# A change to a kernel

A Trainium2 kernel in raw Bass. Each change is traced through the code before it is run; then its result is given, and at the end why.

## The inputs

From the reference program:

~~~python
D_MODEL = 1024
BATCH = 1
SEQ = 512
DEPTH = 1
GRID_W = 64
CTX_LEN = 256
GLA_HEADS = 4
GLA_DK = 64
GLA_DV = 128
GLA_KEY = GLA_HEADS * GLA_DK
GLA_VAL = GLA_HEADS * GLA_DV
GLA_RANK = 16
GLA_CHUNK = 64
GATE_NORMALIZER = 16.0
POOL_WINDOWS = (2, 4, 8, 16)
POOL_GROUPS = 4
POOL_CH = 128
POOL_WIDTH = POOL_GROUPS * POOL_CH
N_BRANCHES = 2
N_EXPERTS = 16
D_EXPERT = 1024
EC_CAPACITY = 2
EPS = 1e-6
CTX_COLS = (GLA_KEY, GLA_VAL, GLA_RANK, GLA_RANK)
N_CTX_COLS = GLA_KEY + GLA_VAL + 2 * GLA_RANK
ALL_COLS = (N_CTX_COLS, GLA_KEY, GLA_VAL, POOL_WIDTH, N_BRANCHES * D_MODEL)
D_IN = N_CTX_COLS + GLA_KEY + GLA_VAL + POOL_WIDTH + N_BRANCHES * D_MODEL
DEPTH_2 = 2
HEAD_DIM = 64
ROPE_THETA = 10000.0
NORM_EPS = 1e-6
QUERY_BLOCK = 128
N_MEM = 256
SWA_HEADS = 8
SWA_KV_HEADS = 2
SWA_WINDOW = 128
NSA_HEADS = 8
NSA_KV_GROUPS = 2
NSA_CMP_BLOCK = 32
NSA_CMP_STRIDE = 16
NSA_SEL_BLOCK = 64
NSA_N_SEL = 16
NSA_WINDOW = 512
NSA_FORCE_BONUS = 1e4
MLA_HEADS = 8
N_BRANCH = 3
def setup_inputs(seed=0):
    out = dict(first_inputs(seed))
    for name, value in second_inputs(seed + 1).items():
        if name != "x":
            out[name + "_2"] = value
    return out
def setup_inputs(seed=0):
    import zlib
    import numpy as np
    out = dict(_drawn_inputs(seed))
    spreads = {}
    factors = {'ctx': 2.72,
     'c_ctx': 3.761,
     'norm1_g': 6.382,
     'norm2_g': 7.023,
     'b_decay': 6.935,
     'gla_norm_g': 8.0,
     'swa_sinks_2': 5.187,
     'nsa_pe_k_2': 8.0,
     'nsa_pe_v_2': 2.712,
     'mla_q_norm_2': 4.65,
     'mla_kv_norm_2': 2.802,
     'norm_xattn_2': 3.425}
    for name, (base, spread) in spreads.items():
        noise = np.random.default_rng([zlib.crc32(name.encode()), seed]).standard_normal(out[name].shape)
        drawn = base * np.exp(spread * noise) if base else spread * noise
        out[name] = jnp.asarray(drawn.astype(out[name].dtype))
    for name, factor in factors.items():
        out[name] = (out[name] * factor).astype(out[name].dtype)
    return out
~~~

## The kernel

This version passes the check below. Parts that the changes do not touch are left out, as marked.

~~~python
from collections import namedtuple
from contextlib import ExitStack
import concourse.bass as bass
from concourse import mybir
import numpy as np
F32 = mybir.dt.float32
I32 = mybir.dt.int32
U32 = mybir.dt.uint32
ALU = mybir.AluOpType
ACT = mybir.ActivationFunctionType
AX = mybir.AxisListType
P = 128
T, D, CTX, MEM = 512, 1024, 256, 256
# ... lines 14 to 19 left out
HEADS, HD = 8, 64
NCMP = (T - 32) // 16 + 1
CB = 32
# ... lines 23 to 28 left out
RING = 8
# ... lines 30 to 39 left out
SLOTS_ONE, SLOTS_EXPERT, SLOTS_LAYER = slots_of(TILES_ONE), TILES_EXPERT // SLOT, slots_of(TILES_LAYER)
SLOTS_MEM = TILES_MEM // SLOT
MEM_PAIRS = (1, 2, 3, 4)
EXPERT = [entry for pair in range(E // 2) for step in range(6)
# ... lines 44 to 49 left out
def ring_places():
    first = [(SLOTS_ONE + i) % RING for i in range(RING)]
# ... lines 52 to 55 left out
    last, before, count, used = {}, [], [], {}
    for s, p in enumerate(place):
        before.append(last.get(p))
        last[p] = s
# ... lines 60 to 63 left out
def numbered(stages):
    first, n = {}, 0
    for name, count in stages:
        first[name] = n
# ... lines 68 to 104 left out
    for key, nk in ([(("m", 0), KD), ("rms_2", KD), ("rms_f1", KD)]
                    + [((name, l), nk) for l in range(LAYERS)
                       for name, nk in (("mix", KD), ("q", 3), ("kv", 2), ("x", KD), ("f", KD))
                       if l or name != "mix"]
                    + [("final", KD)]):
# ... lines 110 to 114 left out
    at, n = {}, 0
    for name, width in parts:
        at[name] = (n, width)
# ... lines 118 to 141 left out
    add = np.full((TT, P, CB), MASKED / 10, np.float32)
# ... lines 143 to 153 left out
    same = (r[:, None] // CHUNK) == (r[None, :] // CHUNK)
# ... lines 155 to 170 left out
def two_blocks(nc, stream, xT_d, ctxT_d, memT_d, pos_d, cst_d, cs1_d, cse_d, inv_d, pr1_d, pr2_d, out_d):
    ctx = ExitStack()
    with ctx:
# ... lines 174 to 188 left out
        bank = ctx.enter_context(nc.psum_tensor("bank", [P, 8, 512], F32))
# ... lines 190 to 237 left out
        first_parts = Parts(
            xfold=[four(a) for a in (sq[:, :, :].rearrange("p b t -> p (b t)"), oT_tail,
# ... lines 240 to 270 left out
        more = arena[:, ARENA - MORE * SLOT * P:ARENA].rearrange("p (s c) -> p s c", s=MORE)
# ... lines 272 to 277 left out
        Q = carve(4096, "p (m t) -> p m t", m=8)
# ... lines 279 to 285 left out
        probs = carve(3 * 2 * T, "p (b g n) -> p b g n", b=3, g=2)
# ... lines 287 to 292 left out
        cmpb = [carve(32 * NCMP, "p (m g c) -> p m g c", m=16, g=2),
                probs.rearrange("p b g n -> p (b g n)")[:, 0:32 * NCMP].rearrange("p (m g c) -> p m g c", m=16, g=2)]
        cmp_hid = carve(2 * CB, "p (g c) -> p g c", g=2)
        cmp_hid4 = carve(8 * CB, "p (g t c) -> p g t c", g=2, t=4)
        shifted = [K[:, 2:4, :], K[:, 4:6, :]]
        kcmp = carve(CB)
        vcmp = carve(4 * P, "p (t d) -> p t d", t=4)
        nbias = carve(4 * 8, "p (b n) -> p b n", b=4)
        den = carve(4 * 8, "p (b n) -> p b n", b=4)
        rden = carve(4 * 8, "p (b n) -> p b n", b=4)
        xfold = [lat[:, 2 * i:2 * i + 2, :].rearrange("p m t -> p (m t)") for i in range(3)] + [carve(4 * H2)]
        xfold = [a.rearrange("p (k t) -> p k t", k=4) for a in xfold]
        pflat = probs.rearrange("p b g n -> p (b g n)")
# ... lines 306 to 312 left out
        yfold = [a.rearrange("p m t -> p (m t)").rearrange("p (k t) -> p k t", k=4)
                 for a in (K[:, 0:2, :], K[:, 2:4, :], Q[:, 0:2, :], Q[:, 2:4, :])]
        out_sums = [a.rearrange("p (g n) -> p g n", g=2) for a in (V[:, 0:1024], V[:, 1024:2048])]
        out_sums += [rot, pflat[:, 0:1024].rearrange("p (g n) -> p g n", g=2)]
        parts = [first_parts, Parts(xfold, gate_sums, branch_sums, branch4, ofold, oq, yfold, out_sums)]
# ... lines 318 to 320 left out
        cosR, sinR = probs[:, 0, 0, :], probs[:, 0, 1, :]
# ... lines 322 to 336 left out
        def c_(name):
            o, w = CST[name]
            return cst[:, o:o + w]
        def p1(name, i=None):
            o, w = PR1[name]
            return pr1[:, o:o + w] if i is None else pr1[:, o + i:o + i + 1]
        def p2(name, i=None):
            o, w = PR2[name]
            return pr2[:, o:o + w] if i is None else pr2[:, o + i:o + i + 1]
# ... lines 346 to 397 left out
        scored, biased, exped, scaled = sem("scored"), sem("biased"), sem("exped"), sem("scaled")
# ... lines 399 to 424 left out
        out_ready = sem("out_ready")
        class Numbers:
            def __init__(self, first, made_sem, taken_sem, base, shift=0, fixed=None):
                self.first, self.made_sem, self.taken_sem = first, made_sem, taken_sem
                self.base, self.shift, self.fixed = base, shift, fixed or {}
            def no(self, name, t=0):
                return self.first[name] + t
            def bank(self, n):
                return bank[:, self.fixed.get(n, BANK0 + (self.base + n + self.shift) % BANKS), :]
            def wait_made(self, eng, n):
                eng.wait_ge(self.made_sem, self.base + n + 1)
            def wait_taken(self, eng, n):
# ... lines 437 to 451 stand in the diff
                k0 = max(0, qt - 1)
                for t in range(4):
                    pair(0, qt, P * (qt + 1 - k0), "window",
                         [[(Q[r, t, now], K[r, 0, P * k0:P * (qt + 1)]) for r in half]],
                         [[vtok[:, j, r] for j in range(k0, qt + 1)] for r in half],
                         [(r, slice(P * t, P * t + P)) for r in half], sink=t, end=t == 3)
            for qt in reversed(range(TT)):
# ... lines 459 to 467 stand in the diff
                    compressed()
                for t in range(4):
                    for branch in (1, 2):
                        pair(1, qt, P * (qt + 1), "causal",
                             [[(Q[r, 4 + t, now], K[r, branch - 1, 0:P * (qt + 1)]) for r in half]],
# ... lines 473 to 497 stand in the diff
        UNITS = units()
        N_UNITS = len(UNITS)
        SECTION = [[u for u in UNITS if u["sec"] == s] for s in range(4)]
        kv_d = [nc.dram_tensor(f"memory_kv{l}", (P, 2048), F32, kind="Internal").ap() for l in range(LAYERS)]
        block = ctx.enter_context(nc.Block())
        @block.sync
        def _(sp):
            def wait_free(s):
                if s < SLOTS_ONE:
                    sp.wait_ge(slot_read, s + 1)
                    return
                if s >= LAYER_AT[0]:
                    sp.wait_ge(slot_read, s + 1 - 6 * (E // 2) - SLOTS_MEM)
                    return
                kind, q, k = EXPERT[s - SLOTS_ONE]
                if kind == "memory":
# ... lines 514 to 516 left out
                else:
                    pair, step = divmod(q, 6)
                    sp.wait_ge((gate_made, up_made, gate_made, up_made, y_made, y_made)[step],
                               2 * pair + (0, 0, 1, 1, 0, 1)[step] + 1)
            for s in range(SLOTS):
                if BEFORE[s] is not None:
# ... lines 523 to 527 left out
        def _(pe):
# ... lines 529 to 567 left out
            def gemm(n, rhs, nk, width=T, m=P, normed=None):
                b = begin(n)
                for k in range(nk):
                    if normed is not None:
# ... lines 572 to 588 left out
            def ms_sum(key, width=T):
# ... lines 590 to 594 left out
                mm(bank[:, MS_BANK, 0:width], c_("ones"), sq[:, 0, 0:width], True, False, free=False)
                pe.wait_ge(squared, sq0 + nk)
                mm(bank[:, MS_BANK, 0:width], c_("ones"), sq[:, 1, 0:width], False, True).then_inc(ms_made, 1)
            def product(b, lhs, rhs, count, first, told, after=None):
                for k in range(count):
                    ins = mm(b[:, 0:H2], lhs(k), rhs(k), first and k == 0, k == count - 1, loose=True)
                    if after is not None:
                        after(k)
                ins.then_inc(told, 1)
# ... lines 604 to 613 left out
            def merge(e):
                xfold, gate_sums, branch_sums, _, ofold, oq, _, _ = parts[min(e, 1)]
                for i in range(4):
# ... lines 617 to 638 left out
                    product(bank[:, 1, :], sums(1), lambda k: xfold[1][:, k, :], 4, True, mprod_made)
                    if e == 0 and i == 0:
                        pe.wait_ge(o_made, 3)
                    product(bank[:, 2, :], sums(0), lambda k: xfold[0][:, k, :], 4, True, mprod_made)
# ... lines 643 to 660 left out
                    product(bank[:, 1, :], sums(2), lambda k: xfold[2][:, k, :], 4, False, mprod_made)
# ... lines 662 to 673 left out
                    product(bank[:, 1, :], tiles(1, 1), lambda k: xfold[3][:, k, :], 4, False, mprod_made)
# ... lines 675 to 901 left out
            def part(n, ks):
# ... lines 903 to 932 left out
            def intra(s):
                pr, m = s // 4, s % 4
                pe.wait_ge(masked, s + 1)
                for dr in range(2):
                    for i in range(2):
                        hh = 2 * pr + i
# ... lines 939 to 951 left out
            def head_sum(hh):
                if hh:
                    pe.wait_ge(rstd_o, hh)
                pe.wait_ge(o_squared, hh + 1)
                mm(bank[:, MS_BANK, :], c_("ones"), osq[:, hh, :], True, True).then_inc(o_summed, 1)
# ... lines 957 to 1049 left out
            def square_sum(t):
                pe.wait_ge(both_squared, t + 1)
                mm(bank[:, 0, :], c_("ones"), sq[:, t % 2, :], t == 0, t == KD - 1, free=False).then_inc(both_summed, 1)
            def both(b, lhs, told):
                for k in range(8):
# ... lines 1055 to 1057 left out
                    ins.then_inc(slot_read if k < 7 else told, 1)
# ... lines 1059 to 1116 left out
            for l in range(LAYERS):
# ... lines 1118 to 1256 left out
                def mla_taken(kind, i):
                    N[0].wait_taken(pe, no("mla", MLA[kind, i]))
# ... lines 1259 to 1302 left out
            ms_sum("final")
        @block.scalar
        def _(act):
# ... lines 1306 to 1308 left out
            def norm_squares(key, src, width=T, ready=None, tiles=None):
                i, sq0, add0, nk = NORMS[key]
                for k in range(nk) if tiles is None else tiles:
                    if ready is not None:
# ... lines 1313 to 1316 left out
            def norm_root(key, slot_, features, width=T):
                i = NORMS[key][0]
                act.wait_ge(ms_made, i + 1)
                act.activation(rstd[:, slot_, 0:width], bank[:, MS_BANK, 0:width], ACT.Ln, bias=c_("eps"),
                               scale=1.0 / features)
                act.drain()
                act.activation(rstd[:, slot_, 0:width], rstd[:, slot_, 0:width], ACT.Exp, scale=-0.5
# ... lines 1324 to 1330 left out
            act.activation(gboth, gboth, ACT.Exp, scale=0.5).then_inc(gain_made, 1)
# ... lines 1332 to 1335 left out
            for i, (src, width) in enumerate(((x, T), (hc, CTX))):
# ... lines 1337 to 1345 left out
                act.activation(rstd[:, i, 0:width], bank[:, 3 + i, 0:width], ACT.Ln, bias=c_("eps"), scale=1.0 / D)
                act.drain()
                act.activation(rstd[:, i, 0:width], rstd[:, i, 0:width], ACT.Exp, scale=-0.5).then_inc(rstd_made, 1)
# ... lines 1349 to 1356 left out
            for d in range(4):
# ... lines 1358 to 1360 left out
                act.activation(las[:, 1, :], las[:, 1, :], ACT.Exp, scale=-1.0)
                act.drain()
                act.activation(las[:, 1, :], las[:, 1, :], ACT.Ln, bias=1.0).then_inc(la_log, 1)
# ... lines 1364 to 1367 left out
                act.activation(kd, las[:, 2, :], ACT.Exp, scale=-s).then_inc(expo_kd, 1)
                act.activation(decay[:, d, :], las[:, 0, :].rearrange("p (c t) -> p c t", c=12)[:, :, 63 if d < 2 else 0],
                               ACT.Exp, scale=s)
                if d == 0:
                    N.wait_made(act, n1("v", 1))
                act.activation(qe[:, d, :], las[:, 0, CTX:], ACT.Exp, scale=s)
                act.activation(qm[:, d, :], las[:, 1, CTX:], ACT.Exp, scale=s)
                act.activation(km[:, d, :], las[:, 1, CTX:], ACT.Exp, scale=-s).then_inc(expo_out, 1)
# ... lines 1376 to 1380 left out
            for hh in range(4):
                N.wait_taken(act, n1(f"g{hh}"))
                act.activation(gT[:, hh, :], gT[:, hh, :], ACT.Silu).then_inc(g_silu, 1)
                act.wait_ge(heads_done, hh + 1)
                act.activation(osq[:, hh, :], bank[:, hh, :], ACT.Square).then_inc(o_squared, 1)
                act.wait_ge(o_summed, hh + 1)
                if hh >= 2:
                    act.wait_ge(o_made, hh - 1)
                act.activation(rstd[:, hh % 2, :], bank[:, MS_BANK, :], ACT.Ln, bias=c_("eps"), scale=1.0 / DV)
                act.drain()
                act.activation(rstd[:, hh % 2, :], rstd[:, hh % 2, :], ACT.Exp, scale=-0.5).then_inc(rstd_o, 1)
            pool_gate(7, sig[:, 1, :])
            def gates(N, name, count, func, first, between=None):
                for t in range(first, count):
                    if t == 2 and between is not None:
# ... lines 1396 to 1400 left out
            def merge_gates(e, between=None):
                for i in range(4):
# ... lines 1403 to 1414 left out
                    if between is not None:
# ... lines 1416 to 1433 left out
            act.activation(aff[:, 1, :, :], aff[:, 0, :, :], ACT.Exp).then_inc(affe, 1)
# ... lines 1435 to 1493 left out
            act.activation(rstd[:, 0, :], bank[:, 0, :], ACT.Ln, bias=c_("eps2"), scale=1.0 / D)
            act.drain()
            act.activation(rstd[:, 0, :], rstd[:, 0, :], ACT.Exp, scale=-0.5).then_inc(both_root, 1)
            for l in range(LAYERS):
                N = Numbers(LAYS[l][0], made2, taken2, LAY_BASE[l], LAY_SHIFT[l], LAY_FIXED)
                no = N.no
                ub = l * N_UNITS
                def attend(sec, between=None):
                    us = SECTION[sec]
                    for s in range(len(us) + 3):
                        if s < len(us):
                            u = us[s]
                            n = ub + u["n"]
                            act.wait_ge(biased, n + 1)
                            if u["kind"] == "cmp":
                                p = probs[:, n % 3, :, 0:4 * CB]
                                act.activation(p, p, ACT.Exp).then_inc(exped, 1)
                            else:
# ... lines 1512 to 1521 stand in the diff
                            n = ub + u["n"]
                            act.wait_ge(turned, n + 1)
                            if n >= 2:
                                act.wait_ge(pv_made, n - 1)
                            act.activation(probsT[:, n % 2, :, 0:P * u["nb"]], bank[:, 4:6, 0:P * u["nb"]], ACT.Copy
                                           ).then_inc(turned_out, 1)
                        if s >= 3 and us[s - 3]["end"]:
                            u = us[s - 3]
                            qt = u["qt"]
                            act.wait_ge(pv_made, ub + u["n"] + 1)
                            act.activation(OT[:, :, P * qt:P * qt + P],
                                           bank[:, 6 + u["og"] % 2, :].rearrange("p (k t) -> p k t", k=4), ACT.Copy
                                           ).then_inc(o_out, 1)
                        if between is not None:
# ... lines 1536 to 1541 left out
                def rotated(name, j, quarters, told=True):
# ... lines 1543 to 1549 left out
                    if told:
# ... lines 1551 to 1570 left out
                act.activation(cmp_hid4[64:P, :, :, 0:NCMP], bank[:, 0, :][64:P, 0:2 * NCMP]
                               .rearrange("p (g t c) -> p g t c", g=2, t=1).to_broadcast([64, 2, 4, NCMP]), ACT.Silu)
# ... lines 1573 to 1612 left out
            norm_squares("final", lambda k: x[:, k, :], ready=lambda k: act.wait_ge(x_made, LAYERS * KD + k + 1))
            norm_root("final", 0, D)
# ... lines 1615 to 1619 left out
        def _(pool):
# ... lines 1621 to 1624 left out
            for g, w in enumerate(WINDOWS):
# ... lines 1626 to 1668 left out
        def _(dve):
# ... lines 1670 to 1672 left out
            def take(N, n, out, src=None, m=P, width=512):
                N.wait_made(dve, n)
                dve.tensor_copy(out, N.bank(n)[0:m, 0:width] if src is None else src).then_inc(N.taken_sem, 1)
            def norm(src, dst, gain, slot_, nk, width=T, shift=None, inc=None):
                for k in range(nk):
                    ins = dve.scalar_tensor_tensor(out=dst(k), in0=src(k), scalar=gain(k), in1=rstd[:, slot_, 0:width],
                                                   op0=ALU.mult, op1=ALU.mult)
                    if shift is None and inc is not None:
                        ins.then_inc(inc, 1)
                if shift is not None:
                    dr()
                    for k in range(nk):
                        ins = dve.tensor_scalar(dst(k), dst(k), shift(k), None, ALU.add)
                        if inc is not None:
# ... lines 1687 to 1698 left out
            def modulations(i, turned_):
                return dve.tensor_tensor(mods[:, 16 * i:16 * i + 16, :].rearrange("p (j q) c -> p j q c", j=4),
                                         turned_.rearrange("p (q j r) -> p j q r", q=4, j=4)[:, :, :, 0:2],
                                         p1("ada_b")[:, 16 * i:16 * i + 16].rearrange("p (j q c) -> p j q c", j=4, c=1)
                                         .to_broadcast([P, 4, 4, 2]), ALU.add)
# ... lines 1704 to 1736 left out
            def chain_a(d):
                if d >= 1:
                    dve.wait_ge(expo_out, d)
                for i, (o, w) in enumerate(((CTX, T), (0, CTX))):
# ... lines 1741 to 1745 left out
            def chain_b(d):
# ... lines 1747 to 1754 left out
                if d >= 2:
                    dve.tensor_tensor(las[:, 1, :], las[:, 2, :], las[:, 0, :], ALU.subtract)
                    dr()
                    dve.tensor_tensor(ch(las[:, 1, :]), ch(las[:, 1, :]),
                                      ch(las[:, 0, :])[:, :, 63:64].to_broadcast([P, 12, CHUNK]), ALU.add)
# ... lines 1760 to 1762 left out
                mid, last = (31, 63) if d < 2 else (32, 0)
# ... lines 1764 to 1782 left out
            def pool_merge(t, gate):
# ... lines 1784 to 1786 left out
                dve.tensor_tensor(y[:, t, :], gate, N.bank(n), ALU.mult).then_inc(taken1, 2)
# ... lines 1788 to 1837 left out
            def head_out(hh):
                dve.wait_ge(rstd_o, hh + 1)
# ... lines 1840 to 1842 left out
                dve.wait_ge(g_silu, hh + 1)
                dve.tensor_tensor(oT[:, hh, :], oT[:, hh, :], gT[:, hh, :], ALU.mult).then_inc(o_made, 1)
# ... lines 1845 to 1847 left out
            def fold(out, b11, b12, b21, b22, told):
# ... lines 1849 to 1853 left out
                dve.tensor_tensor(out(3), b21, out(1), ALU.subtract).then_inc(told, 1)
            def fold_input(step, xfold):
                (b11, b12), (b21, b22) = [[hq[:, u, :, v, :] for v in range(2)] for u in range(2)]
                if step in (2, 3):
                    dr()
                return dve.tensor_tensor(xfold[(0, 2, 1, 3)[step]], (b12, b22, b22, b21)[step],
                                         (b11, b12, xfold[0], xfold[1])[step], ALU.subtract)
# ... lines 1861 to 1914 left out
            def merge_pairs(e):
                first, last, e2 = e in (1, 4), e in (0, 3, 6), e // 3
# ... lines 1917 to 1988 left out
            def out_round(e2, r):
# ... lines 1990 to 2003 left out
                for g in range(2):
                    dve.wait_ge(oprod_made, 14 * q + g + 1)
                    if e2 == 0:
                        for u in range(2):
                            t = 4 * r + 2 * u + g
                            ins = dve.scalar_tensor_tensor(out=xo_[:, r, u, g, :, :],
                                                           in0=bank[:, one[g], 0:H2].rearrange("p (v t) -> p v t", v=1)
                                                           .to_broadcast([P, 2, H2]), scalar=mods[:, 16 + t, 0:1],
                                                           in1=xo_[:, r, u, g, :, :], op0=ALU.mult, op1=ALU.add)
                    else:
                        ins = dve.tensor_tensor(xo_[:, r, :, g, :, :], xo_[:, r, :, g, :, :],
                                                bank[:, one[g], 0:H2].rearrange("p (u v t) -> p u v t", u=1, v=1)
                                                .to_broadcast([P, 2, 2, H2]), ALU.add)
# ... lines 2017 to 2038 left out
            for s in range(8):
# ... lines 2040 to 2052 left out
                if s == 2:
                    fold_input(0, first_parts.xfold)
                if s == 3:
                    fold_input(2, first_parts.xfold).then_inc(xfold_early, 1)
# ... lines 2057 to 2065 left out
            fold_input(1, first_parts.xfold)
            fold_input(3, first_parts.xfold).then_inc(xfold_made, 1)
# ... lines 2068 to 2080 left out
            dve.tensor_reduce(stat[:, 0, :], lg, AX.X, ALU.max)
            dr()
            dve.tensor_tensor(aff[:, 0, :, :], lg, stat[:, 0, :].rearrange("p (m o) -> p m o", o=1)
                              .to_broadcast([P, TT, E]), ALU.subtract).then_inc(taken1, 1)
            dr().then_inc(affx, 1)
            dve.wait_ge(affe, 1)
            dve.tensor_reduce(stat[:, 1, :], aff[:, 1, :, :], AX.X, ALU.add)
            dr()
            dve.reciprocal(stat[:, 1, :], stat[:, 1, :])
            dr()
            dve.tensor_tensor(aff[:, 2, :, :], aff[:, 1, :, :], stat[:, 1, :].rearrange("p (m o) -> p m o", o=1)
                              .to_broadcast([P, TT, E]), ALU.mult).then_inc(aff_made, 1)
# ... lines 2093 to 2114 left out
            for m in range(TT):
                dve.tensor_tensor(selx[:, m, :, :],
                                  slot_tok[:, m, :].rearrange("p (e c) -> p e c", c=1).to_broadcast([P, E, CAP]),
                                  ce_("iota").rearrange("p (e c) -> p e c", e=1).to_broadcast([P, E, CAP]),
# ... lines 2119 to 2128 left out
            def angles(i):
                s_, c_t, f, sg_ = ((h[:, 1, :], h[:, 0, :], "freq", "sign"),
                                   (h[:, 3, :], h[:, 2, :], "freqM", "signM"))[i]
                dve.tensor_scalar(s_, posf, c_(f), None, ALU.mult)
# ... lines 2133 to 2142 left out
                dve.tensor_scalar(s_, s_, c_(sg_), None, ALU.mult)
# ... lines 2144 to 2187 left out
            for l in range(LAYERS):
# ... lines 2189 to 2193 left out
                def turned_tile(name, j, out, cos_, sin_, factor=1.0, low=0, raw=None):
# ... lines 2195 to 2197 left out
                    if raw is not None:
                        dve.tensor_scalar(raw, N.bank(n), factor, None, ALU.mult)
                    first = turn1 if low == 0 else out
                    dve.scalar_tensor_tensor(out=first, in0=N.bank(n), scalar=factor, in1=cos_, op0=ALU.mult, op1=ALU.mult)
# ... lines 2202 to 2204 left out
                    dve.tensor_tensor(out[low:P, :], first[low:P, :], turn2[low:P, :], ALU.add).then_inc(taken2, 1)
                    dr()
                def attend(sec, between=None):
                    us = SECTION[sec]
                    def told(ins):
                        ins.then_inc(stat_made, 1)
                        stats[0] += 1
                        dve.wait_ge(stat_made, stats[0])
                    for s in range(len(us) + 1):
                        if s < len(us):
                            u = us[s]
                            n, nk = ub + u["n"], u["nk"]
                            S = bank[:, 2 * (n % 2):2 * (n % 2) + 2, :]
                            dve.wait_ge(scored, n + 1)
                            if u["kind"] == "cmp":
                                if n >= 3:
                                    dve.wait_ge(turned, n - 2)
                                o = CB * u["qt"]
                                S4 = S[:, :, 0:nk].rearrange("p g (t c) -> p g t c", t=4)
                                dve.tensor_tensor(S4, S4, c_("cmp_add")[:, o:o + CB]
                                                  .rearrange("p (g t c) -> p g t c", g=1, t=1)
                                                  .to_broadcast([P, 2, 4, CB]), ALU.add)
                                dr()
                                nb8 = nbias[:, n % 4, :].rearrange("p (g t) -> p g t", g=2)
                                told(dve.tensor_reduce(nb8, S4, AX.X, ALU.max, negate=True))
                                dve.tensor_tensor(probs[:, n % 3, :, 0:nk].rearrange("p g (t c) -> p g t c", t=4), S4,
                                                  nb8.rearrange("p g (t c) -> p g t c", c=1).to_broadcast([P, 2, 4, CB]),
                                                  ALU.add).then_inc(biased, 1)
                            else:
                                w = nk
                                if u["kind"] == "window":
                                    o = CST["causal"][0] + P - nk
                                    dve.tensor_tensor(S[:, :, 0:nk], S[:, :, 0:nk],
# ... lines 2238 to 2254 stand in the diff
                            dve.wait_ge(exped, n + 1)
                            if u["kind"] == "cmp":
                                p4 = probs[:, n % 3, :, 0:4 * CB].rearrange("p g (t c) -> p g t c", t=4)
                                r8 = rden[:, n % 4, :].rearrange("p (g t) -> p g t", g=2)
                                told(dve.tensor_reduce(den[:, n % 4, :].rearrange("p (g t) -> p g t", g=2), p4, AX.X, ALU.add))
                                told(dve.reciprocal(rden[:, n % 4, :], den[:, n % 4, :]))
                                told(dve.tensor_tensor(rden[:, n % 4, :], rden[:, n % 4, :],
                                                       sgate[:, u["qt"], :].rearrange("p (h b) -> p h b", b=3)[:, :, 0],
                                                       ALU.mult))
# ... lines 2264 to 2277 stand in the diff
                            between(s)
                dve.wait_ge(loaded_pr2, l * 16 + 16)
                dve.memset(cmp_hid, 0.0)
                dve.memset(cmp_hid4, 0.0)
                dve.memset(vcmp, 0.0)
                if l:
                    wait_root("mix")
                else:
                    dve.wait_ge(both_root, 1)
                root = rstd[:, 0, :]
                mix_gain = gmix0 if l == 0 else p2("norm_mix")
                dve.tensor_tensor(cosR, cosT, root, ALU.mult)
                dve.tensor_tensor(sinR, sinT, root, ALU.mult)
                dr()
                for j in range(5):
                    if j == 1:
                        norm(lambda k: x[:, k, :], lambda k: h[:, k, :], lambda k: mix_gain[:, k:k + 1], 0, KD, inc=h_made)
                    turned_tile("a_fm", j, Q[:, j, :] if j < 4 else K[:, 0, :], cosR, sinR, HD ** -0.5 if j < 4 else 1.0)
                    if j >= 3:
                        for step in (2 * j - 6, 2 * j - 5):
                            ins = fold_input(step, xfold)
# ... lines 2299 to 2314 left out
                def blocks(i, name):
                    for g in range(2):
                        src = shifted[i][:, g, :]
                        win = bass.AP(tensor=src.tensor, offset=src.offset, ap=[list(src.ap[0]), [2, 16], [16, NCMP]])
                        ins = dve.tensor_tensor(cmpb[i][:, :, g, :], win, p2(name).rearrange("p (m o) -> p m o", o=1)
                                                .to_broadcast([P, 16, NCMP]), ALU.add)
# ... lines 2321 to 2323 left out
                def b_tile(name, j):
                    i = (2 * int(name[-1]) + j + 4) % 6
                    turned_tile(name, j, Q[:, 4 + i, :] if i < 4 else K[:, i - 4, :], cosT, sinT,
                                HD ** -0.5 if i < 4 else 1.0, raw=Q[:, i, :] if i < 4 else None)
# ... lines 2328 to 2332 left out
                dve.tensor_copy(kcmp, bank[:, 1, 0:CB])
                dve.wait_ge(cmp_made, 2 * l + 2)
                for t in range(4):
                    r = slice(CB * t, CB * t + CB)
# ... lines 2337 to 2339 left out
                def b_between(s):
# ... lines 2341 to 2343 left out
                    if s == 4:
                        dve.wait_ge(rot_made, l * N_ROT + at + 1)
                        dve.tensor_scalar(Q[:, i, :], N.bank(n), HD ** -0.5, None, ALU.mult)
                        dve.scalar_tensor_tensor(out=turn1, in0=N.bank(n), scalar=HD ** -0.5, in1=cosT,
                                                 op0=ALU.mult, op1=ALU.mult)
                    if s == 5:
# ... lines 2350 to 2352 left out
                        dve.tensor_tensor(Q[:, 4 + i, :], turn1, turn2, ALU.add).then_inc(taken2, 1)
# ... lines 2354 to 2372 left out
                def mla_take(kind, i):
                    n = no("mla", MLA[kind, i])
                    if kind == "key":
                        take(N, n, K[:, i, :])
                        return
                    if kind == "value":
# ... lines 2379 to 2381 left out
                    if kind == "nope":
                        dve.tensor_scalar(Q[:, i, :], N.bank(n), MLA_D ** -0.5, None, ALU.mult).then_inc(taken2, 1)
                    elif kind == "rope":
                        dve.scalar_tensor_tensor(out=Q[:, 4 + i, :], in0=N.bank(n), scalar=MLA_D ** -0.5, in1=cosM,
                                                 op0=ALU.mult, op1=ALU.mult).then_inc(taken2, 1)
                    else:
                        dve.scalar_tensor_tensor(out=turn2, in0=N.bank(n), scalar=MLA_D ** -0.5, in1=sinM,
                                                 op0=ALU.mult, op1=ALU.mult)
                        dr()
                        dve.tensor_tensor(Q[:, 4 + i, :], Q[:, 4 + i, :], turn2, ALU.add).then_inc(taken2, 1)
                        dr()
                for tile in MLA_TILES[0:10]:
                    mla_take(*tile)
                def mla_between(s):
# ... lines 2396 to 2404 stand in the diff
                merge_pairs(3 + 3 * l)
                out_round(1 + l, 0)
                out_round(1 + l, 1)
                def residual(name, tell=False, gain_=None):
                    for t in range(8):
                        n = no(name, t)
                        N.wait_made(dve, n)
                        dve.tensor_tensor(x[:, t, :], N.bank(n), x[:, t, :], ALU.add).then_inc(taken2, 1)
                        if tell:
                            dr().then_inc(x_made, 1)
                        if gain_ is not None:
                            scaled_input(t, gain_)
                wait_root("x")
                for j in range(4):
                    N.wait_made(dve, no("xq", j))
                    dve.scalar_tensor_tensor(out=Q[:, j, :], in0=N.bank(no("xq", j)), scalar=P ** -0.5, in1=rstd[:, 0, :],
# ... lines 2421 to 2451 left out
                def down_sum(p, chunks):
                    s0 = FF_AT[l] + 2 * NFF + 6 * p
                    parts = []
                    for c in chunks:
# ... lines 2456 to 2460 left out
                        parts.append(([a[:, 4 * c:4 * c + n, :] for a in down_sums],
# ... lines 2462 to 2523 left out
                def finished(t):
                    dr().then_inc(x_made, 1)
                    if gain_ is not None:
                        scaled_input(t, gain_)
                for p in range(4):
                    q = 4 * l + p
                    xq = xflat[:, 2 * T * p:2 * T * p + 2 * T].rearrange("p (i t) -> p i t", i=4)
                    def add_product(i, b, part):
                        dr()
                        dve.wait_ge(down_made, 7 * q + i + 1)
                        dve.tensor_tensor(xq[:, part, :], xq[:, part, :], bank[:, b, 0:H2], ALU.add).then_inc(down_taken, 1)
                    dve.wait_ge(down_made, 7 * q + 1)
                    dve.tensor_tensor(xq, xq, bank[:, 0, 0:H2].rearrange("p (i t) -> p i t", i=1)
                                      .to_broadcast([P, 4, H2]), ALU.add).then_inc(down_taken, 1)
# ... lines 2538 to 2549 left out
            dve.wait_ge(rstd_made, NORMS["final"][0] + 3)
# ... lines 2551 to 2560 left out
def weight_stream(w):
    stream = np.zeros((SLOTS, P, SLOT * P), np.float32)
    at = [0]
    def put(block, tiles=1):
        s, c = divmod(at[0], SLOT)
# ... lines 2566 to 2576 left out
        at[0] = slots * SLOT
# ... lines 2578 to 2631 left out
    for e in range(0, E, 2):
        for step, (half, name) in enumerate(((0, "w_gate_e"), (0, "w_up_e"), (1, "w_gate_e"), (1, "w_up_e"),
# ... lines 2634 to 2640 left out
    for l in range(LAYERS):
# ... lines 2642 to 2647 left out
        def merge(b, name):
            branch = w[name][l]
            if b < 2:
                branch = branch.reshape(2, 4, HD, D).transpose(1, 0, 2, 3).reshape(4 * P, D)
# ... lines 2652 to 2676 left out
        for kind, i in MLA_TILES:
# ... lines 2678 to 2742 left out
def kernel(**inputs):
# ... lines 2744 to 2756 left out
    args = [nc.dram_tensor(name, a.shape, mybir.dt.from_np(a.dtype), kind="ExternalInput").ap()
            for name, a in arrays.items()]
    args.append(nc.dram_tensor("outT", (P, KD, T), F32, kind="ExternalOutput").ap())
# ... lines 2760 to 2762 left out
~~~

## The check

Each version is built for the chip and then run in the instruction-level simulator with its race detector on. The run must end, and the outputs must be finite and agree with the reference within bounds. A version can fail by a data race, a semaphore race, a deadlock, NaN or inf, wrong values, a read of memory that it has not written, or a refusal by the build. The simulator fills memory that was never written with NaN and refuses most reads of bytes that still belong to an earlier tile.

## Change 1, to the kernel above

~~~diff
--- before.py
+++ after.py
@@ -437,15 +437,23 @@
                 eng.wait_ge(self.taken_sem, self.base + n + 1)
         def units():
             out = []
-            def pair(sec, qt, nk, kind, qk, values, outs, first=True, final=True, sink=None, gate=None, end=False):
+            def pair(sec, qt, nk, kind, qk, values, outs, first=True, final=True, sink=None, gate=None, end=False, joins=False):
                 nb = nk // P
-                pv = [(outs[i][0], outs[i][1], values[i][b], i, slice(P * b, P * b + P),
+                u, j = (out[-1], 1) if joins else (None, 0)
+                pv = [(outs[i][0], outs[i][1], values[i][b], i, slice(nk * j + P * b, nk * j + P * b + P),
                        first and b == 0, final and b == nb - 1)
                       for b, i in ([(b, i) for b in range(nb) for i in range(2)] if sec < 3 else
                                    [(b, i) for i in range(2) for b in range(nb)])]
-                out.append(dict(sec=sec, qt=qt, nk=nk, nb=nb, kind=kind, sink=sink, gate=gate, end=end,
-                                s=[(i, slice(0, nk), q, k, part is qk[0], part is qk[-1])
-                                   for part in qk for i, (q, k) in enumerate(part)], pv=pv))
+                s = [[(i, slice(nk * j, nk * j + nk), q, k, part is qk[0] and j == 0, part is qk[-1]) for i, (q, k) in enumerate(part)]
+                     for part in qk]
+                if joins:
+                    u["subs"], u["nb"], u["end"] = 2, 2 * nb, end
+                    u["s"] = [a + b for a, b in zip(u["s"], s)]
+                    u["gate"] = u["gate"] and u["gate"] + [gate]
+                    u["pv"] += pv
+                    return
+                out.append(dict(sec=sec, qt=qt, nk=nk, nb=nb, subs=1, kind=kind, sink=sink, gate=gate and [gate], end=end,
+                                s=s, pv=pv))
             half = [slice(64 * g, 64 * g + 64) for g in range(2)]
             for qt in reversed(range(TT)):
                 now = slice(P * qt, P * qt + P)
@@ -459,9 +467,9 @@
                 now = slice(P * qt, P * qt + P)
                 last = qt == TT - 1
                 def compressed():
-                    out.append(dict(sec=1, qt=qt, nk=4 * CB, nb=1, kind="cmp", sink=None, gate=0, end=last,
-                                    s=[(g, slice(CB * t, CB * t + CB), Q[half[g], t, now], kcmp[half[g], :], True, True)
-                                       for t in range(4) for g in range(2)],
+                    out.append(dict(sec=1, qt=qt, nk=4 * CB, nb=1, subs=1, kind="cmp", sink=None, gate=None, end=last,
+                                    s=[[(g, slice(CB * t, CB * t + CB), Q[half[g], t, now], kcmp[half[g], :], True, True)
+                                        for t in range(4) for g in range(2)]],
                                     pv=[(half[g], slice(P * t, P * t + P), vcmp[:, t, half[g]], g, slice(0, P),
                                          t == 0 and not last, last) for t in range(4) for g in range(2)]))
                 if not last:
@@ -473,25 +481,27 @@
                              [[vtok[:, j, P * branch + r.start:P * branch + r.stop] for j in range(qt + 1)] for r in half],
                              [(r, slice(P * t, P * t + P)) for r in half],
                              first=last and t == 0 and branch == 1, final=branch == 2 and not last,
-                             gate=(3 * t + branch, 3 * (t + 4) + branch), end=t == 3 and branch == 2 and not last)
+                             gate=(3 * t + branch, 3 * (t + 4) + branch), end=t == 3 and branch == 2 and not last,
+                             joins=branch == 2 and qt < 2)
                 if last:
                     compressed()
             for qt in reversed(range(TT)):
                 now = slice(P * qt, P * qt + P)
-                for t in range(4):
+                for t in (0, 1, 2, 3) if qt >= 2 else (0, 2, 1, 3):
                     pair(2, qt, P * (qt + 1), "causal",
                          [[(Q[r, t, now], K[r, t, 0:P * (qt + 1)]) for r in half],
                           [(Q[r, 4 + t // 2, now], K[r, 4, 0:P * (qt + 1)])
                            for r in (slice(32 * (t % 2), 32 * (t % 2) + 32), slice(64 + 32 * (t % 2), 96 + 32 * (t % 2)))]],
                          [[vmla[:, j, 64 * hh:64 * hh + 64] for j in range(qt + 1)] for hh in (2 * t, 2 * t + 1)],
-                         [(r, slice(P * t, P * t + P)) for r in half], end=t == 3)
+                         [(r, slice(P * t, P * t + P)) for r in half], end=t == 3, joins=t >= 2 and qt < 2)
             for qt in range(TT):
                 now = slice(P * qt, P * qt + P)
                 for t in range(2):
                     pair(3, qt, MEM, "full", [[(Q[:, hh, now], K[:, hh, 0:MEM]) for hh in (2 * t, 2 * t + 1)]],
                          [[vmla[:, j, P * hh:P * hh + P] for j in range(2)] for hh in (2 * t, 2 * t + 1)],
-                         [(slice(0, P), slice(P * hh, P * hh + P)) for hh in (2 * t, 2 * t + 1)], end=t == 1)
+                         [(slice(0, P), slice(P * hh, P * hh + P)) for hh in (2 * t, 2 * t + 1)], end=t == 1, joins=t == 1)
             for i, u in enumerate(out):
+                u["s"] = [entry for part in u["s"] for entry in part]
                 u["n"] = i
                 u["og"] = 4 * u["sec"] + (TT - 1 - u["qt"] if u["sec"] < 3 else u["qt"])
             return out
@@ -1512,10 +1522,12 @@
                                 if n >= 3:
                                     act.wait_ge(turned, n - 2)
                                 w = u["nk"] + (u["sink"] is not None)
-                                for side in range(2):
-                                    ins = act.activation(probs[:, n % 3, side, 0:w], bank[:, 2 * (n % 2) + side, 0:w],
-                                                         ACT.Exp, bias=nbias[:, n % 4, side:side + 1],
-                                                         accum_out=den[:, n % 4, side:side + 1])
+                                for i in range(2 * u["subs"]):
+                                    side, j = divmod(i, u["subs"])
+                                    c = slice(u["nk"] * j, u["nk"] * j + w)
+                                    ins = act.activation(probs[:, n % 3, side, c], bank[:, 2 * (n % 2) + side, c],
+                                                         ACT.Exp, bias=nbias[:, n % 4, i:i + 1],
+                                                         accum_out=den[:, n % 4, i:i + 1])
                                 ins.then_inc(exped, 1)
                         if 1 <= s <= len(us):
                             u = us[s - 1]
@@ -2238,17 +2250,27 @@
                                                       cst[:, o:o + nk].rearrange("p (g c) -> p g c", g=1)
                                                       .to_broadcast([P, 2, nk]), ALU.add)
                                 elif u["kind"] == "causal":
-                                    dve.tensor_tensor(S[:, :, nk - P:nk], S[:, :, nk - P:nk],
-                                                      c_("causal").rearrange("p (g c) -> p g c", g=1)
-                                                      .to_broadcast([P, 2, P]), ALU.add)
+                                    if u["subs"] == 1:
+                                        dve.tensor_tensor(S[:, :, nk - P:nk], S[:, :, nk - P:nk],
+                                                          c_("causal").rearrange("p (g c) -> p g c", g=1)
+                                                          .to_broadcast([P, 2, P]), ALU.add)
+                                    else:
+                                        Sj = S[:, :, 0:2 * nk].rearrange("p g (j c) -> p g j c", j=2)[:, :, :, nk - P:nk]
+                                        dve.tensor_tensor(Sj, Sj, c_("causal").rearrange("p (g j c) -> p g j c", g=1, j=1)
+                                                          .to_broadcast([P, 2, 2, P]), ALU.add)
                                 if u["sink"] is not None:
                                     w = nk + 1
                                     dve.tensor_copy(S[:, :, nk:w], p2("sinks").rearrange("p (g t) -> p g t", g=2)
                                                     [:, :, u["sink"]:u["sink"] + 1])
                                 if u["kind"] != "full":
                                     dr()
-                                dve.tensor_reduce(nbias[:, n % 4, 0:2], S[:, :, 0:w], AX.X, ALU.max, negate=True
-                                                  ).then_inc(biased, 1)
+                                if u["subs"] == 1:
+                                    ins = dve.tensor_reduce(nbias[:, n % 4, 0:2], S[:, :, 0:w], AX.X, ALU.max, negate=True)
+                                else:
+                                    ins = dve.tensor_reduce(nbias[:, n % 4, 0:4].rearrange("p (g j) -> p g j", g=2),
+                                                            S[:, :, 0:2 * nk].rearrange("p g (j c) -> p g j c", j=2),
+                                                            AX.X, ALU.max, negate=True)
+                                ins.then_inc(biased, 1)
                         if s >= 1:
                             u = us[s - 1]
                             n = ub + u["n"]
@@ -2264,14 +2286,15 @@
                                 dve.tensor_tensor(p4, p4, r8.rearrange("p g (t c) -> p g t c", c=1)
                                                   .to_broadcast([P, 2, 4, CB]), ALU.mult).then_inc(scaled, 1)
                             else:
-                                told(dve.reciprocal(rden[:, n % 4, 0:2], den[:, n % 4, 0:2]))
-                                for side in range(2):
-                                    p = probs[:, n % 3, side, 0:u["nk"]]
-                                    r = rden[:, n % 4, side:side + 1]
+                                told(dve.reciprocal(rden[:, n % 4, 0:2 * u["subs"]], den[:, n % 4, 0:2 * u["subs"]]))
+                                for i in range(2 * u["subs"]):
+                                    side, j = divmod(i, u["subs"])
+                                    p = probs[:, n % 3, side, u["nk"] * j:u["nk"] * (j + 1)]
+                                    r = rden[:, n % 4, i:i + 1]
                                     if u["gate"] is None:
                                         ins = dve.tensor_scalar(p, p, r, None, ALU.mult)
                                     else:
-                                        g = u["gate"][side]
+                                        g = u["gate"][j][side]
                                         ins = dve.tensor_scalar(p, p, r, sgate[:, u["qt"], g:g + 1], ALU.mult, ALU.mult)
                                 ins.then_inc(scaled, 1)
                         if between is not None:
@@ -2396,9 +2419,9 @@
                     if s < 3:
                         for tile in MLA_TILES[10 + 2 * s:12 + 2 * s]:
                             mla_take(*tile)
-                    if s in (8, 10, 12, 14):
-                        ins = fold_input(s // 2 - 4, xfold)
-                        if s == 14:
+                    if s in (4, 5, 6, 7):
+                        ins = fold_input(s - 4, xfold)
+                        if s == 7:
                             ins.then_inc(xfold_made, 1)
                 attend(2, mla_between)
                 merge_start(l, 2)
~~~

### Trace

1. The hunks, in order.
- `pair`: gains `joins`; a joined pair extends `out[-1]` (`subs` 2, `nb` doubled, columns `nk*j`), its score matmuls get first-flag `part is qk[0] and j == 0`; `s` is nested per part; `gate` becomes a list.
- `compressed`: `subs=1`, `gate=None`, nested `s`.
- Section 1: branch 2 joins branch 1 for `qt < 2`.
- Section 2: order (0, 2, 1, 3) for `qt < 2`, `t >= 2` joins.
- Section 3: `t == 1` joins; `s` is flattened.
- ACT: `2*subs` Exp instructions, `nbias`/`den` column `i`.
- DVE: causal add and max over `j`; reciprocal and scaling over `2*subs` columns.
- `mla_between`: `fold_input` moves from s = 8, 10, 12, 14 to 4..7.

2. Unit counts, TT = 512/128 = 4. Section 0: 16. Section 1: qt 3, 2 give 9 each, qt 1, 0 give 5 each: 28. Section 2: 4+4+2+2 = 12. Section 3: 4. N_UNITS goes from 76 to 60 and stays even, so `n % 2` with or without `ub` names the same bank. `end`: section 2 at qt 1 runs t=0 new, t=2 joins (`end` False), t=1 new, t=3 joins (`end` True), the last unit of that qt. Section 1 t=3 branch 2 (joined, `qt < 2`) and section 3 t=1 likewise close their qt.

3. Sizes. Causal qt=1: nk=256, 2·nk=512; qt=0: 256 columns; section 3: MEM=256, 512 columns. A bank holds 512 fp32, `probs` rows are T=512 wide, `bank[:, 4:6, 0:P*nb]` has nb at most 4, as qt=3 already has. `nbias` uses columns 0:4 of 8. Joined units have `sink` None, so w = nk and slice `c` ends at 512 at most.

4. Do two score groups in one bank destroy each other? The Trainium skill, "PSUM — Partial Sum Buffer", states that a first-flag matmul clears the written-bits of the whole bank on its quadrants, that a later matmul without the flag overwrites where the bit is clear and adds where it is set, and that a second first-flag breaks an open group. Section 2, qt=1, unit (t=0, t=2), flattened: part 0 = side 0 j0 (first, cols 0:256), side 1 j0 (first), side 0 j1 (no flag, cols 256:512), side 1 j1; part 1 = the same four, no flag, last. Each side has its own bank; all outputs cover 128 query partitions. One first-flag per bank, disjoint columns: j1 part 0 overwrites, part 1 adds onto set bits. Sections 1 and 3 have one part: j0 first and last, j1 overwrites cleared columns.

5. Row tiles. The same page warns that writes from different row tiles into one bank collide. Part 1 uses rows `32*(t%2)` and `64+32*(t%2)`. Joining t=0 with t=2 gives rows 0:32 for both on side 0; t=1 with t=3 gives 32:64 for both. Part 0 uses `half[i]` for both j. So j0 and j1 never differ in row tile within a part. The boundary part 0 to part 1 on side 0 (rows 0:64, then 0:32 or 32:64) now has sequence s0, s1, s0, s1 | s0: the row groups of consecutive bank-0 writes overlap, with one side-1 matmul between, the spacing a single unit has. The PE loop over `u["s"]` is left out.

6. PV flags. In section 2 `first` defaults True, so every t starts with `first and b == 0`. Joined `pv` for qt=1: t=0 b0 (first), b1 (final), then t=2 b0 (first), b1 (final), out columns 0:128 then 256:384. Each group is complete before the next first-flag, which clears bits and not data; order 0, 2, 1, 3 leaves the four column blocks intact for the `OT` copy. Section 1, qt<2: `compressed()` runs before with `t == 0 and not last` first, the pairs add with first False; joining keeps their issue order. Section 3: i-major groups, hh 0, 1 then 2, 3, each closed before the next.

7. PV columns. Slice `nk*j + P*b`: qt=1, j=1 gives 256:384 and 384:512; qt=0, j=1 gives 128:256. With nb = 4 and 2, the ACT copy writes `probsT[..., 0:P*nb]`, which covers them, block b of `probs` landing at P·b. The transpose loop is left out; the printed copy uses `u["nb"]`, which is doubled.

8. Statistic indices. DVE writes `nbias[:, n%4, 0:4]` as "(g j)": index 2g+j. ACT takes `divmod(i, 2)` = (side, j), i = 2·side+j: equal. With subs 1, `divmod(i, 1)` = (i, 0), the old form. `den[i]` is written by accum_out for i 0..3 before `exped`, raised by the last Exp; DVE reads `den` 0:4 after `wait_ge(exped, n + 1)`; `rden` follows `told`. All four columns are written in the same unit before they are read.

9. Causal mask. `Sj` = columns nk−128:nk of each j: qt=1 gives 128:256 and 384:512; qt=0 gives 0:128 and 128:256, the diagonal blocks. `dr()` follows for kind "causal". Shapes [P, 2, 2, 128] and the reduce input [P, 2, 2, nk] have three free dims, one PSUM input, fp32 writes, the form of `S4` with its [P, 2, 4, CB] broadcast. For "full" the reduce reads after `scored` n+1 both column halves, written by j0 and j1.

10. Gates. Section 1: `gate and [gate]` = [(3t+1, 3t+13)], joined adds (3t+2, 3t+14); `u["gate"][j][side]` picks branch j+1. Sections 2, 3: None stays None through `u["gate"] and ...`. The cmp branches never read `u["gate"]` in the printed lines.

11. `between` hooks. Section 2 has 12 units, DVE s runs 0..12; the old s=14 would never occur. New steps 0, 1, 2, 3 at s=4..7, `xfold_made` once at s=7, count unchanged. Steps 2, 3 read `xfold[0]`, `xfold[1]` after `dr()`. `b_between` shows s = 4, 5, inside 0..28; its remaining lines and PE/ACT hooks are left out.

12. Is the earlier fold a write over live data? `xfold[0..2]` alias `lat[:, 0:6]`, read by the MLA gemms on PE. `mla_take` runs tiles 0:10 before `attend`, then 10..15 at s=0, 1, 2. Step 0 writes `xfold[0]` at s=4, after those takes on the DVE queue; `take` begins with `wait_made`, so the gemm of a taken tile has completed. Sixteen tiles fit 4 key, 4 value, 4 nope, 2 rope, 2 turned. The wait in the nope/rope branches and `MLA_TILES` are left out. A further order: at s=4 DVE has passed `scored` for unit 4, whose matmul needs taken Q and K tiles. `xfold[3]` has its own carve; `hq` is only read.

13. Rotation waits. `turned` n−2, `pv_made` n−1, `n%3`, `n%4` count one increment per unit; the change alters work per unit, not increments. No wait was removed, no allocation grows.

14. Weighing. No certain fault was found. Possible ones, by likelihood: the earlier `fold_input` over `lat` (race), an omitted hook or count tied to the old unit numbers (hang), a bank conflict in joined scores. The riskiest new access is the j=1 score matmul into a bank shared with j=0, closed by `part is qk[0] and j == 0` and the (0, 2, 1, 3) order. The forecast is a pass.

Verdict before the run: it passes the check (chance of passing: 77 in 100).

### Result

The version passed the check. It also gave the right result on a Trainium2 chip.

## Why change 1 passed

A near version failed with a data race:

~~~text
PsumBankConflict: PSUM bank conflict (core 0): PE WRITE(bank) and the earlier PE WRITE(bank) both use PSUM bank 0, partitions 0-31, and nothing orders them: the earlier instruction is PE instruction #3617 and engine PE is only synchronized with PE instructions through #3588. PSUM collision: two Tensor Engine matmuls from different row tiles (stationary operands at SBUF partitions 0 and 32, tiling mode 32x128) write the same PSUM bank quadrant (partitions 0-127 and 0-127) without ordering. The PE array runs different row tiles of one tiling mode concurrently; on trn2 this is NRT error 1004 (PSUM_COLLISION) at 4 or more fp32 columns per matmul and silently wrong sums at 1-2 columns.
[cut]
~~~

From that version to this one:

~~~diff
--- before.py
+++ after.py
@@ -488,5 +488,5 @@
             for qt in reversed(range(TT)):
                 now = slice(P * qt, P * qt + P)
-                for t in range(4):
+                for t in (0, 1, 2, 3) if qt >= 2 else (0, 2, 1, 3):
                     pair(2, qt, P * (qt + 1), "causal",
                          [[(Q[r, t, now], K[r, t, 0:P * (qt + 1)]) for r in half],
@@ -494,5 +494,5 @@
                            for r in (slice(32 * (t % 2), 32 * (t % 2) + 32), slice(64 + 32 * (t % 2), 96 + 32 * (t % 2)))]],
                          [[vmla[:, j, 64 * hh:64 * hh + 64] for j in range(qt + 1)] for hh in (2 * t, 2 * t + 1)],
-                         [(r, slice(P * t, P * t + P)) for r in half], end=t == 3, joins=t % 2 and qt < 2)
+                         [(r, slice(P * t, P * t + P)) for r in half], end=t == 3, joins=t >= 2 and qt < 2)
             for qt in range(TT):
                 now = slice(P * qt, P * qt + P)
~~~

Joining puts two heads' scores into one PSUM bank, so the exposed place is part 1 of section 2, whose stationary operands are 32-row slices: `slice(32 * (t % 2), ...)` on side 0 and `slice(64 + 32 * (t % 2), ...)` on side 1.

The deciding rule is in the Trainium skill, "PSUM — Partial Sum Buffer", and the message repeats it: different row tiles of one tiling mode may not write one bank and quadrant unordered.

The near version has `range(4)` with `joins=t % 2 and qt < 2`, pairing t=0 with t=1. On side 0 the rows are 0:32 for j=0 and 32:64 for j=1, both into the same bank, in columns 0:256 and 256:512 at qt=1. That fits the message's "SBUF partitions 0 and 32, tiling mode 32x128", bank 0; #3617 is likely the j=0 matmul. Disjoint columns do not help.

The passing version uses `(0, 2, 1, 3)` with `joins=t >= 2 and qt < 2`, pairing heads of equal `t % 2`: 0:32 twice or 32:64 twice on side 0, 64:96 twice or 96:128 twice on side 1. Before the change each unit wrote one 32-row tile per bank, so the same slices were safe. `part is qk[0] and j == 0` keeps one first-flag per bank.

The trace in hindsight. Step 5 decided it: "t=0 with t=2 gives rows 0:32 for both on side 0", with step 4 for the first-flag. Step 5's part boundary rested partly on spacing; what fits the message is that the 64-row and 32-row parts differ in tiling mode, and the PE loop was left out. Step 7 (transpose loop), step 11 (other hooks) and step 12 (`MLA_TILES`, its split into kinds a guess) rested on left-out lines. The passing check settles those doubts, the earlier `fold_input` over `lat` and counts tied to old unit numbers; the chip run gave the right result as well.

To carry over. When two units' matmuls are merged into one PSUM bank, list the start partition and height of each stationary operand per bank: row tiles of one tiling mode at different starts that write one bank and quadrant with nothing ordering them collide even on disjoint columns, so order them or pair units that share the row tile, and keep a single first-flag where the groups are open at once in one bank and quadrant.
